# A change to a kernel

A Trainium2 kernel in raw Bass. Each change is traced through the code before it is run; then its result is given, and at the end why.

## The inputs

From the reference program:

~~~python
D_MODEL = 1024
BATCH = 1
SEQ = 512
DEPTH = 2
N_META = 16
EXPAND = 2
D_INNER = EXPAND * D_MODEL
N_A = DEPTH // 2
N_B = DEPTH - N_A
GLA_HEADS = 4
GLA_DK_TOTAL = D_INNER // 2
GLA_HEAD_K = GLA_DK_TOTAL // GLA_HEADS
GLA_HEAD_V = D_INNER // GLA_HEADS
GLA_GATE_RANK = 16
GLA_GATE_NORMALIZER = 16.0
GLA_CHUNK = 16
GLA_IN_COLS = 2 * GLA_DK_TOTAL + D_INNER + GLA_GATE_RANK + D_INNER
FOX_HEADS = 16
FOX_HEAD_DIM = D_INNER // FOX_HEADS
FOX_BLOCK = 128
FOX_IN_COLS = 2 * D_INNER
KV_COLS = 2 * D_INNER + FOX_HEADS
RMS_EPS = 1e-6
NEG_INF = -1e30
kernel_name = "gla_fox_yoco_meta_hybrid"
_drawn_inputs = setup_inputs
def setup_inputs(seed: int = 0) -> dict:
    key = jax.random.key(seed)
    ks = jax.random.split(key, 16)
    f32 = jnp.float32
    nrm = lambda k, shape, scale: jax.random.normal(k, shape, f32) * scale
    return {
        "x": nrm(ks[0], (BATCH, SEQ, D_MODEL), 1.0),
        "meta_tokens": nrm(ks[1], (N_META, D_MODEL), 1.0),
        "norm_g": 1.0 + nrm(ks[2], (DEPTH, D_MODEL), 0.02),
        "gla_w_in": nrm(ks[3], (N_A, D_MODEL, GLA_IN_COLS), D_MODEL ** -0.5),
        "gla_w_gate_up": nrm(ks[4], (N_A, GLA_GATE_RANK, GLA_DK_TOTAL), GLA_GATE_RANK ** -0.5),
        "gla_b_gate": nrm(ks[5], (N_A, GLA_DK_TOTAL), 0.02),
        "gla_head_norm_g": 1.0 + nrm(ks[6], (N_A, GLA_HEAD_V), 0.02),
        "gla_w_out": nrm(ks[7], (N_A, D_INNER, D_MODEL), 0.5 * D_INNER ** -0.5),
        "kv_norm_g": 1.0 + nrm(ks[8], (D_MODEL,), 0.02),
        "fox_w_kv": nrm(ks[9], (D_MODEL, KV_COLS), D_MODEL ** -0.5),
        "fox_b_forget": nrm(ks[10], (FOX_HEADS,), 0.02),
        "fox_w_in": nrm(ks[11], (N_B, D_MODEL, FOX_IN_COLS), D_MODEL ** -0.5),
        "fox_w_out": nrm(ks[12], (N_B, D_INNER, D_MODEL), 0.5 * D_INNER ** -0.5),
        "final_norm_g": 1.0 + nrm(ks[13], (D_MODEL,), 0.02),
    }
def setup_inputs(seed=0):
    import zlib
    import numpy as np
    out = dict(_drawn_inputs(seed))
    spreads = {}
    factors = {'norm_g': 4.274,
     'gla_b_gate': 8.0,
     'gla_head_norm_g': 8.0,
     'kv_norm_g': 8.0,
     'fox_b_forget': 8.0,
     'final_norm_g': 2.746}
    for name, (base, spread) in spreads.items():
        noise = np.random.default_rng([zlib.crc32(name.encode()), seed]).standard_normal(out[name].shape)
        drawn = base * np.exp(spread * noise) if base else spread * noise
        out[name] = __import__('jax').numpy.asarray(drawn.astype(out[name].dtype))
    for name, factor in factors.items():
        out[name] = (out[name] * factor).astype(out[name].dtype)
    return out
~~~

## The kernel

This version passes the check below. Parts that the changes do not touch are left out, as marked.

~~~python
import concourse.bass as bass
from concourse import mybir
from contextlib import ExitStack
F32 = mybir.dt.float32
F32R = mybir.dt.float32r
I32 = mybir.dt.int32
ALU = mybir.AluOpType
ACT = mybir.ActivationFunctionType
AX = mybir.AxisListType
P = 128
D_MODEL = 1024
D_INNER = 2 * D_MODEL
META = 16
SEQ = 512
T = META + SEQ
HALF = T // 2
KT = D_MODEL // P
BLK = 128
NBLK = SEQ // BLK
# ... lines 20 to 27 left out
FOX_HEADS = 16
FOX_Q_SCALE = (D_INNER // FOX_HEADS) ** -0.5
YT = D_INNER // P
EPS = 1e-6
LO_RING, HI_RING = 6, 4
# ... lines 33 to 35 left out
C_ONES = C_HEAD + FOX_HEADS
# ... lines 37 to 48 left out
KEYS = [META + BLK * (b + 1) for b in range(NBLK)]
SUB_AT = [sum(KEYS[:b]) for b in range(NBLK)]
SUB_ALL = sum(KEYS)
PR_W = [BLK * (b + 2) for b in range(NBLK - 1)] + [T]
# ... lines 53 to 59 left out
ROOTS = ["x", "h0", "h1", "h2", "h3", "x2"]
HS = SEQ // 2
VH = 4
S0, NS = 2, 12
WARM = 12
R_HI, R_MID, R_LO, R_ALL = 0, 32, 64, 64 + META
ROOT_AT, CUM_AT = 272, 432
def gla_strips(h):
    return [f"Q{h}0", f"Q{h}1", f"K{h}0", f"K{h}1", f"V{h}0", f"R{h}0", f"V{h}1", f"R{h}1", f"V{h}2", f"R{h}2", f"V{h}3", f"R{h}3"]
def gla_jobs(h):
    first = ["Q00", "Q01", "K00", "G00", "G01"] if h == 0 else [f"Q{h}0", f"G{h}1", f"Q{h}1", f"K{h}0"]
    return (first + [f"K{h}1", f"V{h}0", f"R{h}0", f"X{h}0", f"V{h}1", f"R{h}1", f"V{h}2", f"A{h}0", f"X{h}1", f"R{h}2",
                     f"A{h}1", f"X{h}2", f"V{h}3", f"A{h}2", f"X{h}3", f"R{h}3", f"A{h}3"] + ([f"G{h + 1}0"] if h + 1 < GLA_HEADS else []))
def strassen(h):
    return S0 <= h < NS
def fox_group(h):
# ... lines 76 to 82 stand in the diff
    ends = [] if group is None else [f"m{group}"]
    jobs += [f"a{h}"] + ends if strassen(h + 1) else ends + [f"q{h + 1}", f"a{h}"]
# ... lines 85 to 97 stand in the diff
_last = {}
for _job in JOBS:
    _area = None
    if _job[0] == "A" or _job in ("LOW", "G00", "G01"):
        PLACE[_job] = 4
    elif _job[0] == "a":
        PLACE[_job] = 7
    elif _job[0] == "u":
        PLACE[_job] = 8
    elif _job[0] in "XG" or _job in ("K00", "LOWF"):
        PLACE[_job] = 6
    elif _job[0] == "k":
        PLACE[_job] = 2
    elif _job[0] == "m":
        PLACE[_job], _area = (0, 0) if _job == "m0" else (3, 2)
    elif _job[0] == "q":
        PLACE[_job] = 0
    elif _job[0] == "r":
        PLACE[_job] = 1
    elif _job[0] == "w":
        PLACE[_job] = 2 - 2 * (int(_job[1:]) % 2)
    else:
        PLACE[_job] = 2 * (_slots % 2)
        _slots += 1
    _area = PLACE[_job] if _area is None else _area
# ... lines 123 to 129 stand in the diff
AT = {c: n for n, c in enumerate(LOADED)}
LOADS = [sum(CHUNKS[m][0] != "e" for m in range(n % LO_RING, n + 1, LO_RING)) for n in range(len(CHUNKS))]
PRODUCTS = (1, 5, 2, 6, 7, 4, 3)
def made(h, product):
    return len(PRODUCTS) * (h - S0) + PRODUCTS.index(product) + 1
OUTPUTS = ("11", "n5", "m", "22", "21", "12")
def output(h, name):
    return len(OUTPUTS) * (h - S0) + OUTPUTS.index(name) + 1
def span(j):
    return BLK * j, min(BLK, T - BLK * j)
def two(ap):
    return ap.rearrange("p (h n) -> p h n", h=2)
def program(nc, xT, consts, vecs, w_low, w_up, w_all, w_f, out, rows_out):
    with ExitStack() as c:
        def sb(name, shape, dt=F32, on=c):
            return on.enter_context(nc.sbuf_tensor(name, shape, dt))
# ... lines 146 to 157 left out
        with ExitStack() as one:
            y = sb("y", [P, YT, T], F32, one)
            raw = sb("raw", [P, LO_RING, CH], F32, one)
        y_lo = sb("y_lo", [P, YT, T], F32R)
        w_lo = sb("w_lo", [P, LO_RING, CH], F32R)
# ... lines 163 to 202 left out
        with ExitStack() as one:
# ... lines 204 to 206 left out
            with ExitStack() as two_:
# ... lines 208 to 211 left out
                with ExitStack() as three:
# ... lines 213 to 218 left out
                    cum_t = sb("cum_t", [P, NBLK, FOX_HEADS], F32, three)
# ... lines 220 to 223 left out
                    pr1 = sb("pr1", [P, PR_W[1]], F32, three)
# ... lines 225 to 231 left out
                    sb("f_rest", [P, 2 * KT * T - 2 * SEQ - 2 * T - VH * P - SUB_ALL - NBLK * FOX_HEADS - 2 * AF_ALL - PR_W[1] - 3 * NBLK - CH], F32, three)
# ... lines 233 to 236 left out
                    pr = [sb(f"pr{b}", [P, PR_W[b]], F32, three) if b != 1 else pr1 for b in range(NBLK)]
# ... lines 238 to 241 left out
        fb, f_a, f_t, f_u = (y[0:FOX_HEADS, i, :] for i in (15, 14, 13, 12))
# ... lines 243 to 246 left out
        t_rows = [[sub[:, 0:BANK], sub[:, BANK:2 * BANK]], [pr[2][:, 0:BANK], pr[3][:, 0:BANK]]]
# ... lines 248 to 285 left out
        sums = nc.dram_tensor("sums", (FOX_HEADS, T), F32, kind="Internal").ap()
        h_loaded = [sem(f"h_loaded{k}") for k in range(KT)]
        w_loaded = [sem(f"w_loaded{n}") for n in range(LO_RING)]
# ... lines 289 to 315 left out
        f_copied, f_sum, f_logit, f_act, f_min, f_log, f_cum, cum_done, cum_made, sums_kept, sub_made, pads = (
            sem(n) for n in ("f_copied", "f_sum", "f_logit", "f_act", "f_min", "f_log", "f_cum", "cum_done",
                             "cum_made", "sums_kept", "sub_made", "pads"))
# ... lines 319 to 329 left out
        def wait_slot(pe, job):
            b = BEFORE[job]
            if b is None:
# ... lines 333 to 336 left out
            elif b == "LOWF":
                pe.wait_ge(f_sum, 3)
            elif kind in "GQKVRXA":
# ... lines 340 to 342 left out
                elif kind == "Q":
                    pe.wait_ge(q_made, 2 * h + n + 1)
                elif kind == "K":
                    pe.wait_ge(k_made, 2 * h + n + 1)
                elif kind == "V":
                    pe.wait_ge(vt_made, 4 * h + n + 1)
                elif kind == "R":
                    pe.wait_ge(r_made, 4 * h + n + 1)
                elif kind == "X":
# ... lines 352 to 354 left out
            else:
# ... lines 356 to 358 left out
                elif kind == "w":
                    pe.wait_ge(o_made, n + 1)
                elif kind == "k":
                    pe.wait_ge(kf_made, n + 1)
                elif kind == "q":
                    pe.wait_ge(qlo_made, n + 1)
                elif kind == "m":
                    pe.wait_ge(end_sum, 3 * (n + 1))
                elif kind == "r":
# ... lines 368 to 370 left out
        def wait_chunk_used(eng, n):
            name = CHUNKS[n]
            if name[0] == "u":
                g, part = int(name[1]), int(name[2])
                if part < VH - 1:
                    eng.wait_ge(u_used, (VH - 1) * g + part + 1)
                else:
                    eng.wait_ge(job_done, JOB[f"u{g}"] + 1)
            elif name[0] in "rqe" and strassen(int(name[1:])):
                eng.wait_ge(prod_done, made(int(name[1:]), {"r": 2, "e": 3, "q": 4}[name[0]]))
            elif name[0] not in "Ww":
                eng.wait_ge(job_done, JOB[name] + 1)
            elif name[2] == "b":
# ... lines 384 to 390 left out
        def _(sp):
            def load(n):
                if n >= LO_RING:
                    wait_chunk_used(sp, n - LO_RING)
                sp.dma_start(raw[:, n % LO_RING, :], w_all[AT[CHUNKS[n]]]).then_inc(w_loaded[n % LO_RING], 16)
# ... lines 396 to 406 left out
            sp.dma_start(f_raw[:], w_f).then_inc(f_loaded, 16)
            sp.wait_ge(up_hi, 1)
            sp.wait_ge(g_stack_zeroed, 1)
            for r in (R_HI, R_MID):
                sp.dma_start(up_stack[r:r + RANK, :].bitcast(F32), up_h.bitcast(F32)).then_inc(up_stacked, 16)
            sp.wait_ge(up_lo, 1)
            sp.dma_start(up_stack[R_LO:R_LO + RANK, :].bitcast(F32), up_l.bitcast(F32)).then_inc(up_stacked, 16)
            def spread_sums(h):
                if h:
                    sp.wait_ge(biased, NBLK * h)
                else:
                    sp.wait_ge(f_cum, 1)
                    sp.dma_start(sums, fb).then_inc(sums_kept, 16)
                    sp.wait_ge(sums_kept, 16)
                for b in range(NBLK):
# ... lines 422 to 428 stand in the diff
            keep = {CHUNK[f"W{d + 1}b"] + LO_RING: d for d in range(1, KT - 1)}
            keep.update({CHUNK["W1b"] + LO_RING: 0, CHUNK["k0"] + LO_RING: KT - 1})
            for n in range(4, len(CHUNKS)):
                if n in spread:
                    spread_sums(spread[n])
                if n in keep:
                    d = keep[n]
                    sp.wait_ge(h_made, d + 1)
                    sp.dma_start(h_keep[:, d, :], hT[:, d, META:T]).then_inc(h_kept, 16)
                if n == CHUNK["w0b"] + LO_RING:
                    done(sp, f"a{FOX_HEADS - 1}")
                    for d in range(KT):
                        sp.dma_start(hT[:, d, META:T], h_keep[:, d, :]).then_inc(h_loaded[d], 16)
                if n in spill:
                    h = spill[n]
# ... lines 444 to 461 left out
        def _(pool):
            nc.gpsimd.memset(y_lo[0:R_ALL, 12:15, :].bitcast(F32), 0.0).then_inc(g_stack_zeroed, 1)
            pool.wait_ge(cst_loaded, 16)
            def mask_sums(h):
                for b in range(NBLK):
                    pool.wait_ge(sub_loaded[b], 16 * (h + 1))
                    diag = sub[:, SUB_AT[b] + KEYS[b] - BLK:SUB_AT[b] + KEYS[b]]
                    nc.gpsimd.tensor_tensor(diag, diag, above, ALU.add).then_inc(sub_made, 1)
            mask_sums(0)
            for h in range(FOX_HEADS):
                if h + 1 < FOX_HEADS:
                    mask_sums(h + 1)
        @block.scalar
        def _(act):
            def split(n):
# ... lines 477 to 481 left out
                else:
                    act.wait_ge(w_loaded[n % LO_RING], 16 * LOADS[n])
                    if name[0] == "q" and strassen(int(name[1:])):
# ... lines 485 to 487 left out
                nc.scalar.activation(w_hi[:, n % HI_RING, :], raw[:, n % LO_RING, :], ACT.Copy).then_inc(hi_made, 1)
            def ahead(name):
                split(CHUNK[name] + AHEAD)
            hi_next = [CHUNK[f"W{KT - 1}b"] + AHEAD + 1]
            def split_to(name):
                while hi_next[0] <= CHUNK[name]:
                    split(hi_next[0])
                    hi_next[0] += 1
# ... lines 496 to 604 left out
            def gla_square(h, v):
# ... lines 606 to 608 left out
                elif h:
# ... lines 610 to 710 left out
            H = FOX_HEADS
# ... lines 712 to 736 left out
            def end_groups_out(g):
                done(act, f"m{g}")
                for n, part in enumerate(end_groups(g)[1:]):
                    r = 32 * (n + 1)
                    nc.scalar.activation(part, bank(slot(f"m{g}"), 0, VH * P, r, r + META), ACT.Copy).then_inc(end_copied, 1)
# ... lines 742 to 757 left out
            def softmax(h):
                for b in range(NBLK):
# ... lines 760 to 762 left out
                    v = pr[b][:, 0:KEYS[b]]
                    nc.scalar.activation(v, v, ACT.Exp, scale=-1.0, bias=top[:, b:b + 1], accum_out=tot[:, b:b + 1]).then_inc(prob_made, 1)
            def scale_probs(h):
                for b in range(NBLK):
                    act.wait_ge(inv_made, NBLK * h + b + 1)
                    v = pr[b][:, 0:KEYS[b]]
                    nc.scalar.activation(v, v, ACT.Copy, scale=inv[:, b:b + 1]).then_inc(prob_scaled, 1)
            def fox_gate(h):
                if strassen(h):
# ... lines 772 to 796 left out
                    nc.scalar.activation(z_hi[:, i, :], y[:, i, 0:SEQ], ACT.Copy).then_inc(zhi_made, 1)
            done(act, "LOWF")
            x = slot("LOWF")
            for r, part in ((32, f_a), (64, f_t), (96, f_u)):
                nc.scalar.activation(two(part), psum[r:r + H, x * BANK:(x + 2) * BANK].rearrange("p (h n) -> p h n", h=2)[:, :, 0:HALF],
                                     ACT.Copy).then_inc(f_copied, 1)
            end_groups_out(0)
            split_to("u02")
            act.wait_ge(x2_normed, 1)
            nc.scalar.activation(x2h[:, 0:4, :], x2n[:, 0:4, :], ACT.Copy).then_inc(x2h_made, 1)
            act.wait_ge(f_logit, 1)
            nc.scalar.activation(f_t, fb, ACT.Abs, bias=vec[0:H, B_F:B_F + 1]).then_inc(f_act, 1)
            act.wait_ge(f_act, 1)
            nc.scalar.activation(f_t, f_t, ACT.Exp, scale=-1.0).then_inc(f_act, 1)
            keys_hi(0)
            act.wait_ge(f_act, 2)
            nc.scalar.activation(f_t, f_t, ACT.Ln, bias=1.0).then_inc(f_act, 1)
            act.wait_ge(x2_normed, 2)
# ... lines 815 to 824 stand in the diff
                nc.scalar.activation(t_hi[:, n], t_raw[:, n], ACT.Copy).then_inc(thi_made, 1)
            for h in range(H):
                g = fox_group(h)
                if h + 1 < H and strassen(h + 1):
                    n = h + 1
                    split_to(f"r{n}")
                    if n == S0:
                        sum_hi_first(n)
                    split_to(f"q{n}")
                    softmax(h)
                    scale_probs(h)
                    fox_gate(h)
                    split_to(f"e{n}")
                    keep_first(n)
                    keys_hi(n)
                    if g is None:
                        split_to(f"k{n + 1}")
                    probs_hi(h)
                    if g is None:
                        summed_queries_hi(n)
                        if strassen(n + 1):
                            split_to(f"r{n + 1}")
                            sum_hi_first(n + 1)
                    else:
                        split_to(f"u{g}1")
                        summed_queries_hi(n)
                        end_groups_out(g)
                        split_to(f"u{g}2")
                        end_values_hi(g)
                        split_to(f"u{g}3")
                        split_to(f"k{n + 1}")
                        split_to(f"r{n + 1}")
                        sum_hi_first(n + 1)
                        split_to(f"q{n + 1}")
                        fox_values_hi(g)
# ... lines 860 to 865 stand in the diff
                    z_high(8, 11)
                softmax(h)
# ... lines 868 to 873 stand in the diff
                    z_high(11, 12)
                fox_gate(h)
                if h + 1 < H:
                    keys_hi(h + 1)
                else:
                    split_to(CHUNKS[CHUNK["w0a"] + AHEAD])
                probs_hi(h)
                if h + 1 == H:
                    z_high(12, H - 1)
                if h == H - 2:
                    done(act, f"k{H - 1}")
                    z_high(0, 4)
                if h + 1 < H:
# ... lines 887 to 895 stand in the diff
                    end_values_hi(g)
                    split_to(f"r{h + 1}")
                    split_to(f"k{h + 2}")
                    fox_values_hi(g)
                    split_to(f"q{h + 2}")
                if h == H - 2:
                    z_high(4, 8)
            ahead("w0b")
            z_high(H - 1, H)
            for d in range(KT - 1):
                if d:
                    ahead(f"w{d}a")
                act.wait_ge(o_made, d + 1)
                if d >= 2:
                    act.wait_ge(acc_made, KT - 1 + max(1, d - 2))
# ... lines 911 to 937 left out
        def _(dve):
            def split(n):
# ... lines 940 to 943 left out
                if name[0] == "r" and strassen(int(name[1:])):
                    dve.wait_ge(sum_made, 4 * (int(name[1:]) - S0 + 1))
                nc.vector.tensor_tensor(w_lo[:, n % LO_RING, :], raw[:, n % LO_RING, :], w_hi[:, n % HI_RING, :].bitcast(F32),
                                        ALU.subtract).then_inc(lo_made, 1)
            def ahead(name):
                split(CHUNK[name] + AHEAD)
            lo_next = [CHUNK["u00"]]
            def split_to(name):
                while lo_next[0] <= CHUNK[name]:
                    split(lo_next[0])
                    lo_next[0] += 1
# ... lines 955 to 1114 left out
            def gla_out(h, v):
# ... lines 1116 to 1123 left out
                elif v > 1:
# ... lines 1125 to 1219 left out
            for d in range(KT):
# ... lines 1221 to 1228 left out
                elif d > 1:
# ... lines 1230 to 1240 left out
            H = FOX_HEADS
# ... lines 1242 to 1244 left out
            x = slot("LOWF")
            dve.wait_ge(f_copied, 1)
            tt(two(fb), halves(x, H), two(f_a), ALU.add, f_sum)
            for n, part in enumerate((f_t, f_u)):
                dve.wait_ge(f_copied, n + 2)
                dve.wait_ge(f_sum, n + 1)
                tt(fb, fb, part, ALU.add, f_sum)
            done(dve, "m0")
            split_to("u00")
            inverse("x2", rstd[:])
            def fox_key(h):
                done(dve, f"k{h}")
                if h:
                    dve.wait_ge(khi_made, h)
                    dve.wait_ge(klo_made, h)
                    if strassen(h - 1):
                        dve.wait_ge(qhi_made, h)
                        dve.wait_ge(qlo_made, h)
                nc.vector.scalar_tensor_tensor(two(fkf[:]), halves(slot(f"k{h}")), -FOX_Q_SCALE if strassen(h) else FOX_Q_SCALE, two(rstd[:]),
                                               op0=ALU.mult, op1=ALU.mult).then_inc(kf_made, 1)
            def keys_lo(h):
                dve.wait_ge(khi_made, h + 1)
                dve.wait_ge(kf_made, h + 1)
                tt(fk_lo[:], fkf[:], fk_hi[:].bitcast(F32), ALU.subtract, klo_made)
            def queries_lo(h):
                dve.wait_ge(qhi_made, h + 1)
                tt(fq_lo[:], bank(slot(f"q{h}")), fq_hi[:].bitcast(F32), ALU.subtract, qlo_made)
# ... lines 1272 to 1275 left out
            def weight_sums(h):
                i = h - S0
                r, q, e = (CHUNK[f"{x}{h}"] for x in "rqe")
                w11, w12 = raw[:, r % LO_RING, 0:CH // 2], raw[:, r % LO_RING, CH // 2:CH]
                w21, w22 = raw[:, q % LO_RING, 0:CH // 2], raw[:, q % LO_RING, CH // 2:CH]
                s2, s4 = raw[:, e % LO_RING, 0:CH // 2], raw[:, e % LO_RING, CH // 2:CH]
                for n in (r, q):
                    dve.wait_ge(w_loaded[n % LO_RING], 16 * LOADS[n])
# ... lines 1284 to 1288 left out
                wait_chunk_used(dve, e - LO_RING)
# ... lines 1290 to 1330 left out
            def fox_values_lo(g):
                for n, b in enumerate(U_ORDER):
                    dve.wait_ge(fvhi_made, NBLK * g + n + 1)
                    nc.vector.scalar_tensor_tensor(fv_lo[:, b, :], bank(4 + b), rtok[:, b:b + 1], fv_hi[:, b, :].bitcast(F32),
                                                   op0=ALU.mult, op1=ALU.subtract).then_inc(fvlo_made, 1)
            def scores(b):
                return (bank(7, 272, 416), bank(7, 0, 272), bank(6, 0, 400), halves(4))[b]
            def subtract_sums(h, b):
                n = KEYS[b]
# ... lines 1340 to 1343 left out
                o, off = pr[b][:, 0:n], sub[:, SUB_AT[b]:SUB_AT[b] + n]
# ... lines 1345 to 1347 left out
            def maximum(h, b):
# ... lines 1349 to 1351 left out
                nc.vector.tensor_reduce(top[:, b:b + 1], pr[b][:, 0:KEYS[b]], op=ALU.min, axis=AX.X).then_inc(max_made, 1)
# ... lines 1353 to 1366 left out
                        dve.wait_ge(prob_scaled, NBLK * h)
                    nc.vector.reciprocal(inv[:, b:b + 1], tot[:, b:b + 1]).then_inc(inv_made, 1)
            def probs_lo(h):
                if h:
                    done(dve, f"a{h - 1}")
                for n, (src, c0, c1, rows) in enumerate(((bank(4), 0, 512, P), (bank(5, 0, 416), 512, 928, P),
                                                         (bank(5, 416, 448, 0, META), 1376, 1408, META), (bank(6, 0, 448), 928, 1376, P))):
                    dve.wait_ge(ahi_made, 4 * h + n + (2 if n == 1 else 1))
                    lo = a_lo[:, c0:c1] if rows == P else a_hi[R_MID:R_MID + META, c0:c1]
                    tt(lo, src, a_hi[0:rows, c0:c1].bitcast(F32), ALU.subtract, alo_made)
            def fox_out(h):
                done(dve, f"a{h}")
                dve.wait_ge(fsilu_made, h + 1)
                tt(y_row(h), bank(slot(f"a{h}")), fsr(h), ALU.mult, fy_made)
            def z_low(n0, n1):
                for i in range(n0, n1):
# ... lines 1383 to 1389 stand in the diff
                   ALU.mult, x2_normed)
            x11, x12, x21, x22 = quarter(x2n, 0, 0), quarter(x2n, 0, 1), quarter(x2n, 1, 0), quarter(x2n, 1, 1)
            def token_sums(late):
                if not late:
                    dve.wait_ge(x2_normed, 2)
                    tt(t_raw[:, 0], x11, x12, ALU.subtract, t_made)
                    dve.wait_ge(t_made, 1)
                    nc.vector.scalar_tensor_tensor(t_raw[:, 1], t_raw[:, 0], -1.0, x22, op0=ALU.mult, op1=ALU.subtract).then_inc(t_made, 1)
                else:
                    dve.wait_ge(sums_kept, 16)
                    tt(t_raw[:, 2], x22, x12, ALU.subtract, t_made)
                    dve.wait_ge(t_made, 2)
                    nc.vector.scalar_tensor_tensor(t_raw[:, 3], t_raw[:, 1], -1.0, x21, op0=ALU.mult, op1=ALU.subtract).then_inc(t_made, 1)
            def token_sums_lo(n):
                dve.wait_ge(thi_made, n + 1)
                tt(t_lo[:, n], t_raw[:, n], t_hi[:, n].bitcast(F32), ALU.subtract, tlo_made)
            def norm_lo(n):
# ... lines 1407 to 1449 stand in the diff
                    n = h + 1
                    if h >= S0:
                        last_sum_of(h)
                        split_to(f"r{n}")
                    maxima(h)
                    split_to(f"r{n}")
                    if n == S0 or fox_group(h - 1) is None:
                        sum_lo_first(n)
                    if h + 1 == S0:
                        token_sums_lo(3)
                    probs_inverse(h)
                    fox_key(n)
                    split_to(f"q{n}")
                    keys_lo(n)
                    split_to(f"e{n}")
# ... lines 1465 to 1467 left out
                    if g is None:
# ... lines 1469 to 1471 left out
                        if strassen(h + 2):
                            weight_sums(h + 2)
                    else:
# ... lines 1475 to 1477 left out
                        split_to(f"u{g}0")
                        end_values_sum(g)
                        split_to(f"u{g}1")
                        end_values_lo(g)
                        split_to(f"u{g}2")
                        split_to(f"u{g}3")
                        weight_sums(h + 2)
                        split_to(f"k{n + 1}")
                        split_to(f"r{n + 1}")
                        sum_lo_first(n + 1)
                        split_to(f"q{n + 1}")
                        fox_values_lo(g)
                    continue
                if strassen(h):
                    last_sum_of(h)
# ... lines 1493 to 1511 stand in the diff
                    split_to(CHUNKS[CHUNK["w0a"] + AHEAD])
                probs_lo(h)
                if h + 1 == H:
                    z_low(12, H - 1)
                if h == H - 2:
                    z_low(0, 4)
                elif g is not None:
                    done(dve, f"m{g}")
                    split_to(f"u{g}1")
                elif S0 < h + 1 < H:
                    split_to(CHUNKS[CHUNK[f"q{h + 1}"] + AHEAD])
                if h + 1 < H:
                    queries_lo(h + 1)
                fox_out(h)
                if h == 0:
                    weight_sums(S0)
                if h == H - 2:
                    split_to(CHUNKS[CHUNK[f"q{h + 1}"] + AHEAD])
                if g is not None:
# ... lines 1531 to 1536 left out
                    fox_values_lo(g)
                    split_to(f"q{h + 2}")
                if h == H - 2:
                    z_low(4, 8)
            z_low(H - 1, H)
            ahead("w0b")
            for d in range(KT - 1):
# ... lines 1544 to 1551 left out
                elif d > 1:
# ... lines 1553 to 1596 left out
        def _(pe):
            def weights(name):
                n = CHUNK[name]
                pe.wait_ge(lo_made, n + 1)
                return w_hi[:, n % HI_RING, :].rearrange("p (k n) -> p k n", n=P), w_lo[:, n % LO_RING, :].rearrange("p (k n) -> p k n", n=P)
            def project(parts, w, x, ktiles, first, last, before=None):
                for k in ktiles:
                    if before is not None:
# ... lines 1605 to 1613 left out
            def strip(job, x, before=None):
                w = weights(job)
                wait_slot(pe, job)
                project(whole(job), w, x, range(KT), 0, KT - 1, before).then_inc(job_done, 1)
            def strip_late(job, x):
                w = weights(job)
                wait_slot(pe, job)
                project([(bank(slot(job)), 0, SEQ)], w, x, range(KT), 0, KT - 1).then_inc(job_done, 1)
# ... lines 1622 to 1632 left out
            def head_sum(h):
# ... lines 1634 to 1636 left out
                for n in range(2):
                    for part in range(2):
                        i = nc.tensor.matmul(halves(4)[:, n, :], ones_r[:], sum_parts[:, part, n * HALF:(n + 1) * HALF], start=part == 0, stop=part == 1)
# ... lines 1640 to 1661 left out
            def gla_scores(h):
# ... lines 1663 to 1673 left out
                def tile(j, u, kind, t):
# ... lines 1675 to 1678 left out
                    elif kind == "32":
# ... lines 1680 to 1748 left out
            strip("Q01", x1)
# ... lines 1750 to 1761 left out
            for h in range(GLA_HEADS):
                if h:
                    strip(f"Q{h}0", x1)
                    gate_logits(h, 1)
                    head_sum(h - 1)
                    strip(f"Q{h}1", x1)
                strip(f"K{h}0", x1, None if h else first_norm)
                strip(f"K{h}1", x1, None if h else first_gates)
                strip(f"V{h}0", x1)
                if h == 0:
                    pe.wait_ge(cst_loaded, 16)
                strip(f"R{h}0", x1)
                gla_transposed(h, 0)
                strip(f"V{h}1", x1)
                strip(f"R{h}1", x1)
                gla_scores(h)
                strip(f"V{h}2", x1)
                gla_attend(h, 0)
                gla_transposed(h, 1)
                strip(f"R{h}2", x1)
                gla_attend(h, 1)
                gla_transposed(h, 2)
                strip(f"V{h}3", x1)
                gla_attend(h, 2)
                gla_transposed(h, 3)
                strip(f"R{h}3", x1)
# ... lines 1788 to 1809 left out
            xk, xq = (zh[:], zl[:]), (x2h[:], x2l[:])
            w = weights("k0")
            wait_slot(pe, "k0")
            project(whole("k0"), w, xk, range(0, KT - 2), 0, KT - 1, lambda k: pe.wait_ge(zl_made, k + 1))
# ... lines 1814 to 1817 left out
            wait_slot(pe, "LOWF")
            low_rank("LOWF", f_w[:], range(KT)).then_inc(job_done, 1)
            def end_values(g):
# ... lines 1821 to 1823 left out
                for k in range(KT):
                    if k % 2 == 0:
                        n = CHUNK[f"u{g}{k // 2}"]
                        pe.wait_ge(w_loaded[n % LO_RING], 16 * LOADS[n])
                    r = 32 * (k % 4)
                    w = raw[:, CHUNK[f"u{g}{k // 2}"] % LO_RING, :].rearrange("p (k n) -> p k n", k=2)
# ... lines 1830 to 1832 left out
            project(whole("k0"), w, xk, range(KT - 2, KT), 0, KT - 1, lambda k: pe.wait_ge(zl_made, k + 1)).then_inc(job_done, 1)
            def sums_by_token():
                pe.wait_ge(f_cum, 1)
                pe.wait_ge(rtok_made, 4)
                for b in range(NBLK):
                    i = nc.tensor.transpose(bank(slot("m0") + 1, CUM_AT + FOX_HEADS * b, CUM_AT + FOX_HEADS * (b + 1)),
                                            fb[:, META + BLK * b:META + BLK * (b + 1)], ident[0:FOX_HEADS, 0:FOX_HEADS])
                i.then_inc(cum_done, 1)
            def fox_values(g):
                if g:
                    pe.wait_ge(alo_made, 4 * VH * g)
                else:
                    pe.wait_ge(f_sum, 3)
                    pe.wait_ge(rooted, len(ROOTS))
                for part in range(VH):
                    n = CHUNK[f"u{g}{part}"]
                    pe.wait_ge(lo_made, n + 1)
                    w = [m.rearrange("p (k n) -> p k n", k=2) for m in (w_hi[:, n % HI_RING, :], w_lo[:, n % LO_RING, :])]
# ... lines 1851 to 1857 stand in the diff
                            if g and k == 0 and b == NBLK - 1:
                                pe.wait_ge(fy_made, VH * g)
                            for a, p in ((0, 0), (0, 1), (1, 0)):
                                i = nc.tensor.matmul(bank(4 + b), xk[a][:, k, b * BLK:(b + 1) * BLK], w[p][:, k % 2, :], start=k == a == p == 0,
                                                     stop=k == KT - 1 and a == 1)
                    if part < VH - 1:
# ... lines 1864 to 1869 stand in the diff
            def fox_scores(h):
                pe.wait_ge(klo_made, h + 1)
                pe.wait_ge(qlo_made, h + 1)
                if h:
                    pe.wait_ge(alo_made, 4 * h)
                    pe.wait_ge(fy_made, h)
                for b in range(NBLK):
                    if h % VH == 0:
                        pe.wait_ge(fvlo_made, NBLK * (h // VH) + (1, 1, 2, 4)[b])
                    bk, c0 = S_AT[b]
                    n = KEYS[b]
                    cols = slice(b * BLK, (b + 1) * BLK)
                    parts = [(bank(bk, c0, c0 + n), 0, n)] if b < NBLK - 1 else [(bank(4, 0, HALF), 0, HALF), (bank(5, 0, HALF), HALF, T)]
                    for o, k0, k1 in parts:
                        nc.tensor.matmul(o, fq_hi[:, cols], fk_hi[:, k0:k1], start=True, stop=False)
                        nc.tensor.matmul(o, fq_hi[:, cols], fk_lo[:, k0:k1], start=False, stop=False)
                        i = nc.tensor.matmul(o, fq_lo[:, cols], fk_hi[:, k0:k1], start=False, stop=True)
                    i.then_inc(score_done, 1)
            def transpose_probs(h):
                if h == 0:
                    pe.wait_ge(pads, NBLK - 1)
                pe.wait_ge(prob_scaled, NBLK * (h + 1))
                for j in range(NBLK):
                    bk, c0 = PT_AT[j]
                    c0 += 32 if j else 0
                    for b in range(j, NBLK):
                        nc.tensor.transpose(bank(bk, c0, c0 + BLK), pr[b][:, BLK * j:BLK * j + BLK], ident)
                        c0 += BLK
                for j in range(1, NBLK + 1):
                    bk, c0 = PT_AT[j]
                    rows = BLK if j < NBLK else META
                    i = nc.tensor.transpose(bank(bk, c0, c0 + 32, 0, rows), pr[j - 1][96:P, BLK * j:BLK * j + rows], ident[96:P, 96:P])
# ... lines 1902 to 1917 left out
            H = FOX_HEADS
# ... lines 1919 to 1924 left out
            def late_part(job, ktiles):
                w = weights(job)
                return project([(bank(slot(job)), 0, SEQ)], w, xq, ktiles, 0, KT - 1)
            def product(o, w, k0, x):
                for k in range(KT // 2):
                    for a, b in PARTS:
                        i = nc.tensor.matmul(o, w[a][:, k0 + k, :], x[b][:, k, :], start=k == a == b == 0, stop=k == KT // 2 - 1 and a == 1)
                i.then_inc(prod_done, 1)
            x11, x12, x21, x22 = ([quarter(x, k, t) for x in xq] for k in range(2) for t in range(2))
            mt1, mt2, t3, t4 = ([t_hi[:, n], t_lo[:, n]] for n in range(4))
            s1w = [m[:].rearrange("p (k n) -> p k n", n=P) for m in (s1_hi, s1_lo)]
            def key_part(h, ktiles):
                return project(whole(f"k{h}"), weights(f"k{h}"), xk, ktiles, 0, KT - 1)
# ... lines 1938 to 1956 left out
                product(bank(0, HS, SEQ), w, 0, t3)
                pe.wait_ge(kf_made, h + 1)
                product(bank(2, 0, HS), w, 4, t4)
            def last_product(h):
                pe.wait_ge(out_made, output(h, "22"))
                product(bank(0, 0, HS), weights(f"e{h}"), 4, x22)
            for h in range(H):
                n = 4 if h % VH == 0 else 0 if strassen(h) else 2
                if h == 0:
                    pe.wait_ge(rtok_made, 4)
                    pe.wait_ge(cum_made, 1)
                if strassen(h):
                    pe.wait_ge(out_made, output(h, "21"))
                    wait_slot(pe, f"k{h + 1}")
                    if n:
# ... lines 1972 to 1983 stand in the diff
                        out_late(0, "a", range(0, 8), z_ready).then_inc(half_done, 1)
                last = fox_group(h) is not None
                if h + 1 < H and strassen(h + 1):
                    first_products(h + 1)
                    transpose_probs(h)
                    middle_products(h + 1)
                    pe.wait_ge(out_made, output(h + 1, "11"))
                    fox_attend(h)
                    if last:
                        end_values(fox_group(h))
                    last_product(h + 1)
                    if last:
                        fox_values(fox_group(h))
                    continue
                if strassen(h):
                    pe.wait_ge(out_made, output(h, "12"))
                transpose_probs(h)
# ... lines 2001 to 2007 stand in the diff
                    out_late(1, "a", range(0, 8)).then_inc(half_done, 1)
                fox_attend(h)
                if last:
                    fox_values((h + 1) // VH)
            out_late(0, "b", range(12, 15), z_ready)
            out_late(1, "b", range(8, 12))
            out_late(0, "b", range(15, 16), z_ready).then_inc(job_done, 1)
            out_late(1, "b", range(12, 16)).then_inc(job_done, 1)
            for d in range(2, KT - 1):
                wait_slot(pe, f"w{d}")
                out_late(d, "a", range(0, 8)).then_inc(half_done, 1)
                out_late(d, "b", range(8, 16)).then_inc(job_done, 1)
            def last_part(half, part, ktiles):
                w = weights(f"w{KT - 1}{part}")
                return project([(bank(slot(f"w{KT - 1}") + half, 0, HS), half * HS, half * HS + HS)], w, zs, ktiles, 0, 15)
# ... lines 2023 to 2056 left out
def kernel(x, meta_tokens, norm_g, gla_w_in, gla_w_gate_up, gla_b_gate, gla_head_norm_g, gla_w_out, kv_norm_g,
# ... lines 2058 to 2065 left out
    def strip(w, c0, n=P):
        return w[:, c0:c0 + n].reshape(KT, P, n).transpose(1, 0, 2).reshape(P, KT * n)
    def rows(w, r0, nk, c0, n):
        return w[r0:r0 + nk * P, c0:c0 + n].reshape(nk, P, n).transpose(1, 0, 2).reshape(P, nk * n)
# ... lines 2070 to 2073 left out
    chunks = []
    for name in LOADED:
        n = int("".join(x for x in name if x.isdigit()))
        if name[0] in "Ww":
            half_rows = name[-1] == "b"
            chunks.append(rows(wo1 if name[0] == "W" else wo2, CH * half_rows, KT, n * P, P))
        elif name[0] in "QKVR":
            h, t = int(name[1]), int(name[2])
            base, per_head = {"Q": (0, CT), "K": (o_k, CT), "V": (o_v, VT), "R": (o_r, VT)}[name[0]]
            chunks.append(strip(w1, base + (h * per_head + t) * P))
        elif name[0] == "u":
            g, part = int(name[1]), int(name[2])
            chunks.append(rows(wkv, 2 * part * P, 2, D_INNER + g * VH * P, VH * P))
        else:
            w, base = {"k": (wkv, 0), "q": (w2, 0), "r": (w2, D_INNER)}[name[0]]
            chunks.append(strip(w, base + n * P))
# ... lines 2090 to 2094 left out
    vec[0:FOX_HEADS, B_F] = arr(fox_b_forget)
# ... lines 2096 to 2102 left out
    for h in range(FOX_HEADS):
# ... lines 2104 to 2106 left out
    ins = {
# ... lines 2108 to 2110 left out
        "w_low": strip(w1, o_low, RANK).reshape(P, KT, RANK),
        "w_up_": arr(gla_w_gate_up)[0],
        "w_all": np.stack(chunks),
        "w_f": strip(wkv, 2 * D_INNER, FOX_HEADS).reshape(P, KT, RANK),
# ... lines 2115 to 2124 left out
~~~

## The check

Each version is built for the chip and then run in the instruction-level simulator with its race detector on. The run must end, and the outputs must be finite and agree with the reference within bounds. A version can fail by a data race, a semaphore race, a deadlock, NaN or inf, wrong values, a read of memory that it has not written, or a refusal by the build. The simulator fills memory that was never written with NaN and refuses most reads of bytes that still belong to an earlier tile. The race detector takes semaphore waits and drains, with what follows from them, as order. Queue order serves between TensorE's matmuls and transposes, except in the row-tile case below; on another engine it does not order a compute instruction's write after an earlier compute instruction's read, whatever the distance. It also counts as data races, when nothing orders them, two engines on one PSUM bank and 32-partition quadrant, reads included; two matmuls from different row tiles of one tiling mode into one bank and quadrant; and two Pool instructions in which different Q7 cores both read or both write the same 16 partitions, the cores being counted from each operand's start partition. A wait on an engine's compute instruction covers its earlier compute instructions. Most reads of SBUF or PSUM bytes last written under another tensor's name are refused, padding included.

## Change 1, to the kernel above

~~~diff
--- before.py
+++ after.py
@@ -76,7 +76,9 @@
     return (h + 1) // VH if h + 1 < FOX_HEADS and (h + 1) % VH == 0 else None
 def fox_step(h):
     group = fox_group(h)
-    jobs = [] if strassen(h) else [f"r{h}"]
+    if h == 0:
+        return ["r0", "q1", "r1", "a0"]
+    jobs = [] if h <= 1 or strassen(h) else [f"r{h}"]
     if h + 1 == FOX_HEADS:
         return jobs + [f"a{h}"]
     jobs += [f"k{h + 1}"]
@@ -85,13 +87,15 @@
     return jobs + ([] if group is None else [f"u{group}"])
 def fox_chunks(h):
     group = fox_group(h)
-    chunks = [] if strassen(h) else [f"r{h}"]
+    if h == 0:
+        return ["r0", "q1", "r1"]
+    chunks = [] if h <= 1 or strassen(h) else [f"r{h}"]
     if h + 1 < FOX_HEADS:
         chunks += [f"k{h + 1}"]
         chunks += [f"r{h + 1}", f"q{h + 1}", f"e{h + 1}"] if strassen(h + 1) else [f"q{h + 1}"]
     return chunks + ([] if group is None else [f"u{group}{c}" for c in range(VH)])
 JOBS = (["LOW"] + [j for h in range(GLA_HEADS) for j in gla_jobs(h)] + [f"W{d}" for d in range(KT)]
-        + ["LOWF", "m0", "k0", "u0", "q0"] + [j for h in range(FOX_HEADS) for j in fox_step(h)] + [f"w{d}" for d in range(KT)])
+        + ["LOWF", "m0", "k0", "u0", "k1", "q0"] + [j for h in range(FOX_HEADS) for j in fox_step(h)] + [f"w{d}" for d in range(KT)])
 JOB = {j: n for n, j in enumerate(JOBS)}
 PLACE, BEFORE = {}, {}
 _slots = 0
@@ -123,7 +127,7 @@
     BEFORE[_job] = _last.get(_area)
     _last[_area] = _job
 CHUNKS = ([c for h in range(GLA_HEADS) for c in gla_strips(h)] + [f"W{d}{half}" for d in range(KT) for half in "ab"]
-          + ["k0", "u00", "u01", "u02", "u03", "q0"] + [x for h in range(FOX_HEADS) for x in fox_chunks(h)]
+          + ["k0", "u00", "u01", "u02", "u03", "k1", "q0"] + [x for h in range(FOX_HEADS) for x in fox_chunks(h)]
           + [f"w{d}{half}" for d in range(KT) for half in "ab"])
 CHUNK = {c: n for n, c in enumerate(CHUNKS)}
 LOADED = [c for c in CHUNKS if c[0] != "e"]
@@ -422,7 +426,7 @@
                     n = KEYS[b]
                     sp.dma_start(sub[:, SUB_AT[b]:SUB_AT[b] + n], sums[h:h + 1, 0:n].to_broadcast([P, n])).then_inc(sub_loaded[b], 16)
             spread = {CHUNK["u01"] + LO_RING: 0}
-            spread.update({CHUNK[f"k{h}"] + LO_RING: h for h in range(1, FOX_HEADS)})
+            spread.update({CHUNK[f"k{h}" if h > 1 else "q1"] + LO_RING: h for h in range(1, FOX_HEADS)})
             spill = {CHUNK["r1"] + LO_RING: 0}
             spill.update({CHUNK[f"q{h + 1}"] + LO_RING: h for h in range(1, NS - 1)})
             back = {CHUNK[f"e{NS - 1}"] + LO_RING + 1 + h // 2: h for h in range(0, NS - 1, 2)}
@@ -815,10 +819,9 @@
             nc.scalar.activation(x2h[:, 4:8, :], x2n[:, 4:8, :], ACT.Copy).then_inc(x2h_made, 1)
             split_to("u03")
             end_values_hi(0)
-            split_to("q0")
             split_to("r0")
-            split_to("k1")
             fox_values_hi(0)
+            split_to("q1")
             queries_hi(0)
             act.wait_ge(t_made, 4)
             for n in range(4):
@@ -860,6 +863,8 @@
                     continue
                 if strassen(h):
                     split_to(f"q{h + 1}")
+                elif h == 0:
+                    split_to("r1")
                 else:
                     split_to(CHUNKS[CHUNK[f"r{h}"] + AHEAD])
                 if h + 1 == H:
@@ -868,6 +873,8 @@
                 scale_probs(h)
                 if g is not None:
                     split_to(f"u{g}0")
+                elif h == 0:
+                    split_to("k2")
                 elif h + 1 < H:
                     split_to(CHUNKS[CHUNK[f"k{h + 1}"] + AHEAD])
                 else:
@@ -887,9 +894,11 @@
                     if g is not None:
                         split_to(f"u{g}1")
                         end_groups_out(g)
-                    else:
+                    elif h:
                         split_to(CHUNKS[CHUNK[f"q{h + 1}"] + AHEAD])
                     queries_hi(h + 1)
+                    if h == 0:
+                        split_to("r2")
                 if g is not None:
                     split_to(f"u{g}2")
                     split_to(f"u{g}3")
@@ -1383,7 +1392,6 @@
                     dve.wait_ge(zhi_made, i + 1)
                     tt(z_lo[:, i, :], y[:, i, 0:SEQ], z_hi[:, i, :].bitcast(F32), ALU.subtract, zlo_made)
             dve.wait_ge(rstd_made, 6)
-            fox_key(0)
             def norm(n):
                 dve.wait_ge(x2g_made, KT)
                 tt(x2n[:, 4 * n:4 * n + 4, :], x2g[:, 4 * n:4 * n + 4, :], rstd[:, META:T].rearrange("p (a n) -> p a n", a=1).to_broadcast([P, 4, SEQ]),
@@ -1407,43 +1415,44 @@
                 dve.wait_ge(x2h_made, n + 1)
                 dve.wait_ge(x2_normed, n + 1)
                 tt(x2l[:, 4 * n:4 * n + 4, :], x2n[:, 4 * n:4 * n + 4, :], x2h[:, 4 * n:4 * n + 4, :].bitcast(F32), ALU.subtract, x2l_made)
+            split_to("u01")
             dve.wait_ge(f_sum, 3)
             tt(fb, fb, rstd[0:H, :], ALU.mult, f_logit)
+            fox_key(0)
             norm(0)
-            split_to("u01")
             dve.wait_ge(f_logit, 1)
             dve.wait_ge(f_act, 1)
             nc.vector.tensor_scalar(fb, fb, vec[0:H, B_F:B_F + 1], 0.0, ALU.add, ALU.min).then_inc(f_min, 1)
+            split_to("u02")
             norm(1)
-            keys_lo(0)
-            for b in range(NBLK - 1):
-                nc.vector.memset(pr[b][:, KEYS[b]:PR_W[b]], 0.0).then_inc(pads, 1)
             dve.wait_ge(f_act, 3)
             dve.wait_ge(f_min, 1)
             tt(f_t, fb, f_t, ALU.subtract, f_log)
             dve.wait_ge(f_log, 1)
             nc.vector.tensor_tensor_scan(fb, ones[0:H, 0:1].to_broadcast([H, T]), f_t, 0.0, ALU.mult, ALU.add).then_inc(f_cum, 1)
+            split_to("u03")
             x = slot("m0") + 1
             dve.wait_ge(rtok_done, 1)
             nc.vector.tensor_copy(rtok[:, 0:NBLK], bank(x, ROOT_AT, ROOT_AT + NBLK * 32).rearrange("p (b n) -> p b n", n=32)[:, :, 0]).then_inc(rtok_made, 1)
             nc.vector.tensor_copy(rtok[0:META, NBLK:NBLK + 1], bank(x, ROOT_AT + 128, ROOT_AT + 129, 0, META)).then_inc(rtok_made, 1)
-            split_to("u02")
+            split_to("k1")
             norm_lo(0)
             end_values_sum(0)
+            norm_lo(1)
+            split_to("q0")
+            keys_lo(0)
+            for b in range(NBLK - 1):
+                nc.vector.memset(pr[b][:, KEYS[b]:PR_W[b]], 0.0).then_inc(pads, 1)
             dve.wait_ge(cum_done, 1)
             nc.vector.tensor_copy(cum_t[:].rearrange("p b h -> p (b h)"), bank(x, CUM_AT, CUM_AT + NBLK * H)).then_inc(cum_made, 1)
-            split_to("u03")
-            norm_lo(1)
             dve.wait_ge(rtok_made, 4)
             end_values_lo(0)
-            split_to("q0")
+            fox_values_lo(0)
+            split_to("r0")
             token_sums(False)
-            split_to("r0")
+            queries_lo(0)
             token_sums(True)
-            fox_values_lo(0)
-            split_to("k1")
-            queries_lo(0)
-            token_sums_lo(0)
+            split_to("q1")
             for h in range(H):
                 g = fox_group(h)
                 if h + 1 < H and strassen(h + 1):
@@ -1493,19 +1502,23 @@
                 maxima(h)
                 if strassen(h):
                     split_to(f"q{h + 1}")
+                elif h == 0:
+                    split_to("r1")
                 elif h + 1 < H:
                     split_to(CHUNKS[CHUNK[f"r{h}"] + AHEAD])
                 probs_inverse(h)
                 if h + 1 == H:
                     z_low(8, 11)
                 if h + 1 < H:
-                    if g is None:
+                    if h == 0:
+                        split_to("k2")
+                    elif g is None:
                         split_to(CHUNKS[CHUNK[f"k{h + 1}"] + AHEAD])
                     fox_key(h + 1)
                     keys_lo(h + 1)
                     if h == 0:
-                        token_sums_lo(1)
-                        token_sums_lo(2)
+                        for i in range(3):
+                            token_sums_lo(i)
                 else:
                     split_to(CHUNKS[CHUNK[f"r{h}"] + AHEAD])
                     z_low(11, 12)
@@ -1851,7 +1864,7 @@
                     if g == 0 and part == 1:
                         pe.wait_ge(rstd_made, 6)
                         rstd_by_token(slot("m0") + 1)
-                    if g == 0 and part == 2:
+                    if g == 0 and part == 3:
                         sums_by_token()
                     for k in (2 * part, 2 * part + 1):
                         for b in range(NBLK):
@@ -1864,6 +1877,7 @@
                         i.then_inc(u_used, 1)
                 i.then_inc(job_done, 1)
             fox_values(0)
+            strip("k1", xk)
             pe.wait_ge(x2l_made, 2)
             strip_late("q0", xq)
             S_AT = [(7, 272), (7, 0), (6, 0), (4, 0)]
@@ -1972,12 +1986,17 @@
                         key_part(h + 1, range(0, n))
                     fox_scores(h)
                     key_part(h + 1, range(n, KT)).then_inc(job_done, 1)
+                elif h == 1:
+                    fox_scores(1)
+                    strip("k2", xk)
                 else:
                     wait_slot(pe, f"r{h}")
                     late_part(f"r{h}", range(0, n))
                     fox_scores(h)
                     late_part(f"r{h}", range(n, KT)).then_inc(job_done, 1)
-                    if h + 1 < H:
+                    if h == 0:
+                        strip_late("q1", xq)
+                    elif h + 1 < H:
                         strip(f"k{h + 1}", xk)
                     else:
                         wait_slot(pe, "w0")
@@ -2001,7 +2020,7 @@
                 if last:
                     end_values((h + 1) // VH)
                 if h + 1 < H:
-                    strip_late(f"q{h + 1}", xq)
+                    strip_late(f"q{h + 1}" if h else "r1", xq)
                 else:
                     out_late(0, "b", range(8, 12), z_ready)
                     wait_slot(pe, "w1")
~~~

### Trace

1. The hunks, in the diff's order.
 - `fox_step`: h=0 gives r0, q1, r1, a0; h=1 loses its leading r1. Job order only.
 - `fox_chunks` and `JOBS`: k1 moves ahead of q0.
 - `CHUNKS`: k1 follows u03. Touches `LOADS`, the `raw`/`w_lo` ring of 6 and the `w_hi` ring of 4.
 - SP `spread`: h=1 is keyed on q1 instead of k1.
 - ACT prologue: `split_to("q0")` and `split_to("k1")` go; `split_to("r0")` stays after `end_values_hi(0)`; `split_to("q1")` follows `fox_values_hi(0)`.
 - ACT loop at h=0: splits to r1, k2, then r2.
 - DVE prologue: `fox_key(0)` moves after `f_logit`; the splits u01, u02, u03, k1, q0, r0, q1 are spread anew; `keys_lo(0)` and the pads move later; `fox_values_lo(0)` and `queries_lo(0)` move earlier.
 - DVE loop at h=0: splits r1 and k2; all of `token_sums_lo(0..2)` there.
 - PE: `sums_by_token` at part 3; `strip("k1")` after `fox_values(0)`; at h=0 `q1` then `r1`; at h=1 scores then `k2`.

2. Job order against PE order. PE issues u0, k1, q0, then at h=0 r0 with the scores inside, q1, the transposes, r1, a0. The list has u0, k1, q0, r0, q1, r1, a0. At h=1 PE does the scores, k2, then the products and a1; the list has k2, a1. The orders agree, so the counts in `job_done` agree.

3. Chunk indices, counting k0 as 0: u00..u03 = 1..4, k1 = 5, q0 = 6, r0 = 7, q1 = 8, r1 = 9, k2 = 10. Formerly q0 = 5, r0 = 6, k1 = 7, q1 = 8, r1 = 9. From q1 on nothing shifts. `LOADED` is derived from `CHUNKS`, and the host loop stacks `w_all` from `LOADED`, so each chunk holds its own weights. This closes.

4. SP. Index 8 loads q1 in the slot of u01 (8 - 6 = 2), after `spread_sums(0)`, which waits `f_cum` 1. For h=1 the spread now sits at q1 + 6 = 14 and waits `biased` for 4, produced by head 0's subtraction. Load 14 comes well past q1, so no early chunk stands behind it that head 0's scores need: r0 and q1 are 7 and 8. No cycle appears from this hunk.

5. Does PE part 3 of u0 wait on something behind u0? `sums_by_token` waits `f_cum` 1 and `rtok_made` 4. On DVE the scan precedes `split_to("u03")`, and the rtok copies follow it, needing `rtok_done` from `rstd_by_token`, issued at part 1. Part 1 needs `lo_made` of u01, and DVE does `split_to("u01")` early. ACT supplies u02 before `x2_normed` is waited for, so the DVE split of u02 between `f_min` and `norm(1)` is fed. `f_act` 3 needs `keys_hi(0)`, hence `kf_made` 1; `fox_key(0)` is before `norm(0)`, so it is available. PE part 3 is reached with u03 split. This closes.

6. The new ACT and DVE order around k1. ACT issues:
 `split_to("u03")`
 `end_values_hi(0)`
 `split_to("r0")`, which is k1, q0, r0 (5, 6, 7)
 `fox_values_hi(0)`.
 DVE issues:
 `split_to("u03")`, the two rtok copies,
 `split_to("k1")`
 `norm_lo(0)`
 `end_values_sum(0)`
 `norm_lo(1)`, `split_to("q0")`, ..., `end_values_lo(0)`.
 Question: can DVE's split of k1 begin before ACT has made k1's high part? The DVE split computes `raw[...]` minus `w_hi[:, n % HI_RING, :]`, so it needs `hi_made` for chunk 5. Its wait line is left out, but the operand is the product of ACT's `nc.scalar.activation(w_hi...)...then_inc(hi_made, 1)`. DVE therefore stands at k1 until ACT passes `end_values_hi(0)`.

7. Could ACT have split k1 earlier through `ahead`? `hi_next` starts at `CHUNK["W7b"] + AHEAD + 1`. W7b is -1 on this count, so k1 would need AHEAD of 6 or more. The high ring has 4 slots, and k1's slot is that of u01 (5 - 4 = 1), which PE uses only in `fox_values(0)`. The printed uses `split_to("u02")` and `split_to("u03")` would then be idle as well. No printed ACT line before `end_values_hi(0)` reaches k1: the last is `split_to("u03")`.

8. Does `end_values_hi(0)` need `end_values_sum(0)`? Both bodies are left out. The printed parts show the chain: `end_groups_out` copies groups 1 to 3 from PSUM to SBUF with `end_copied`; the wait for the slot of an `m` job is `end_sum` at 3 * (n + 1), three adds per group set by the DVE sum. The high/low pairs elsewhere are all an ACT rounding of a finished value followed by a DVE subtraction. A high part of the end values must be rounded from the summed groups, and ACT has no printed summing of its own. So ACT at `end_values_hi(0)` waits for `end_sum`, raised by DVE's `end_values_sum(0)`.

9. Trace of the meeting. ACT: u03 split done, stands at `end_values_hi(0)` waiting for `end_sum` 3. DVE: rtok copied, stands at the k1 split waiting for `hi_made` 5 chunks past k0. DVE reaches `end_values_sum(0)` only after that split; ACT reaches the k1 split only after `end_values_hi(0)`. Each queue is in order for these (the Trainium skill, on PSUM, states that the ScalarE and VectorE queues are strict FIFO), so neither passes the other. In the old order DVE summed after u02 and ACT split q0 afterwards, so the sum was always ahead of any split that followed `end_values_hi(0)`.

10. Can PE free it? PE finishes u0 with u03 split, then stops in `strip("k1")` at `lo_made` for k1. SP and Pool raise neither `hi_made` nor `end_sum`. Nothing outside the pair breaks the cycle.

11. Remaining places. `queries_lo(0)` needs q0's product, after `norm_lo(1)` and k1, q0 splits: ordered. ACT's split of q1 takes k1's high slot (8 - 4 = 4... index 4 is u03), correcting the slot: q1 replaces u03, released by u0's `job_done`. ACT's wait for `t_made` 4 comes after `queries_hi(0)`; DVE's `token_sums(True)` comes after `queries_lo(0)` and needs only `sums_kept`. At h=0 the `thi_made` values are complete before the three `token_sums_lo`. No second cycle is seen.

12. Weighing. The one finding is the ACT/DVE cycle over k1's high part and the end-value sum. It is met on every schedule, before any output, and no earlier fault was found. It rests on the hidden wait inside `end_values_hi`, which the data flow requires. The forecast is a deadlock in the prologue of the second layer.

Verdict before the run: it deadlocks (chance of passing: 6 in 100).

### Result

The version deadlocked.

~~~text
DeadlockException: Deadlock detected!
simulate(): machine quiescent with 20 timeline(s) still parked — deadlock:
  core 0 I-1474: parked on SemWait { wait: SyncWait { sync_type: semaphore, id: 239, ant_name: Some("end_sum"), wait_mode: sem_ge_imm, wait_value: Some(3), wait_reg: None }, receive_overhead_ns: 8 }
  core 0 I-238: parked on SemWait { wait: SyncWait { sync_type: semaphore, id: 126, ant_name: Some("job_done"), wait_mode: sem_ge_imm, wait_value: Some(102), wait_reg: None }, receive_overhead_ns: 0 }
  core 0 I-3352: parked on SemWait { wait: SyncWait { sync_type: semaphore, id: 124, ant_name: Some("hi_made"), wait_mode: sem_ge_imm, wait_value: Some(70), wait_reg: None }, receive_overhead_ns: 7 }
  core 0 I-531: parked on SemWait { wait: SyncWait { sync_type: semaphore, id: 223, ant_name: Some("sub_loaded0"), wait_mode: sem_ge_imm, wait_value: Some(32), wait_reg: None }, receive_overhead_ns: 35 }
[cut]
~~~

## Trying a fix

Steps 6, 8 and 9 found this fault: I-1474 is ACT, waiting for `end_sum` 3, and I-3352 is DVE, waiting for `hi_made` 70, which is k1's (k0 counts as 65). The repair puts `end_values_sum(0)` before DVE's k1 split.

~~~diff
--- before.py
+++ after.py
@@ -1436,7 +1436,7 @@
             nc.vector.tensor_copy(rtok[:, 0:NBLK], bank(x, ROOT_AT, ROOT_AT + NBLK * 32).rearrange("p (b n) -> p b n", n=32)[:, :, 0]).then_inc(rtok_made, 1)
             nc.vector.tensor_copy(rtok[0:META, NBLK:NBLK + 1], bank(x, ROOT_AT + 128, ROOT_AT + 129, 0, META)).then_inc(rtok_made, 1)
-            split_to("k1")
             norm_lo(0)
             end_values_sum(0)
+            split_to("k1")
             norm_lo(1)
             split_to("q0")
~~~

DVE now raises `end_sum` 3 without needing k1, so ACT leaves `end_values_hi(0)` and rounds k1, q0 and r0, whose high slots u00 to u02 are already released. The split stays before `norm_lo(1)`, and no count or ring index changes. The risk is a second fault, in later code that the deadlock hid: the moved token sums, the pads, or r1's slot after q1. Those orders close on the printed lines, so a pass is more likely. Chance of passing: 77 in 100.

The patched version passed the check.

The pass confirms the order: DVE now makes the sum before it needs k1's high part, and no second fault appeared. It was not run on a chip. The patch cures the fault and gives up only the place of k1's low part ahead of `norm_lo(0)` and the sum. That "I-1474 is ACT" is likely, since the message names no engine. "Already released" is not assured for the slots of u01 and u02: `rstd_by_token`, which the rtok copies wait for, comes before part 1's matmuls, so PE may still be using both. PE frees them without k1. That DVE raises `end_sum` 3 "without needing k1" rested on the left-out body of `end_values_sum`; the pass bears it out.

## Why change 1 failed

The deciding rule comes from the code and a skill page: each engine runs its own stream, and the PSUM page of the Trainium skill calls the ScalarE and VectorE queues strict FIFO. The crossed waits would hang a chip too (not run).

The old DVE order protected this: `split_to("u02")`, `norm_lo(0)`, `end_values_sum(0)`, so only chunks that ACT had already split came before the sum.

The trace in hindsight. Step 9 decided it. Two asides are false. Step 7 says "k1's slot is that of u01 (5 - 4 = 1)"; on its own count index 1 is u00, and u01 is 2. Step 11 says `token_sums(True)` "needs only `sums_kept`"; it also has `dve.wait_ge(t_made, 2)`, met by `token_sums(False)`. Steps 6 and 8 rested on left-out wait lines, and the message settles both semaphores and values. Step 7's AHEAD doubt is settled too: k1's high part was not made. Step 11's view that no second cycle exists is borne out by the patched version, which passed.

To carry over. When a change moves a weight chunk earlier in a ring that one engine rounds and another subtracts, check that the first engine's split of it comes before any wait on work the second does after its own split.
